# A change to a kernel

A Trainium2 kernel in raw Bass. Each change is traced through the code before it is run; then its result is given, and at the end why.

## The inputs

From the reference program:

~~~python
D_MODEL = 1024
BATCH = 1
SEQ = 512
DEPTH = 4
N_MIXERS = 3
EPS = 1e-6
N_GLA = (DEPTH + 2) // 3
N_SGU = (DEPTH + 1) // 3
N_FOX = DEPTH // 3
GLA_HEADS = 4
GLA_DK = D_MODEL // (2 * GLA_HEADS)
GLA_DV = D_MODEL // GLA_HEADS
GLA_KD = GLA_HEADS * GLA_DK
GLA_VD = GLA_HEADS * GLA_DV
GLA_RANK = 16
GLA_NORMALIZER = 16.0
GLA_CHUNK = 64
GLA_IN = 2 * GLA_KD + 2 * GLA_VD + GLA_RANK
SGU_WIDTH = D_MODEL
SGU_GROUPS = 4
SGU_GDIM = SGU_WIDTH // SGU_GROUPS
SGU_CHUNK = 128
SGU_IN = 3 * SGU_WIDTH
FOX_HEADS = 16
FOX_DH = 64
FOX_AD = FOX_HEADS * FOX_DH
FOX_BLOCK = 128
FOX_IN = 4 * FOX_AD + FOX_HEADS
FORGET_BIAS_INIT = 2.0
DEPTH_2 = 2
N_MIXERS_2 = 2
NEG_INF = -1e30
MIX_WIDTH = D_MODEL
TOK_WIDTH = 3 * MIX_WIDTH // 4
MEM_WIDTH = MIX_WIDTH // 4
DILATED_GROUPS = ((128, 1), (512, 4), (2048, 16))
ATT_HEAD_DIM = 64
ATT_HEADS = TOK_WIDTH // ATT_HEAD_DIM
HEADS_PER_GROUP = ATT_HEADS // len(DILATED_GROUPS)
BAND_BLOCK = 64
REL_BUCKETS = 32
REL_MAX_DIST = 1024
def setup_inputs(seed=0):
    out = dict(first_inputs(seed))
    for name, value in second_inputs(seed + 1).items():
        if name != "x":
            out[name + "_2"] = value
    return out
def setup_inputs(seed=0):
    import zlib
    import numpy as np
    out = dict(_drawn_inputs(seed))
    spreads = {}
    factors = {'fox_b_f': 75.176, 'dn_out_norm_2': 19.72, 'fox_g_q': 3.718, 'fox_g_k': 3.915}
    for name, (base, spread) in spreads.items():
        noise = np.random.default_rng([zlib.crc32(name.encode()), seed]).standard_normal(out[name].shape)
        drawn = base * np.exp(spread * noise) if base else spread * noise
        out[name] = jnp.asarray(drawn.astype(out[name].dtype))
    for name, factor in factors.items():
        out[name] = (out[name] * factor).astype(out[name].dtype)
    return out
~~~

## The kernel

This version passes the check below. Parts that the changes do not touch are left out, as marked.

~~~python
import itertools
from contextlib import ExitStack
import concourse.bass as bass
from concourse import mybir
F32 = mybir.dt.float32
F32R = mybir.dt.float32r
I8 = mybir.dt.int8
BF16 = mybir.dt.bfloat16
ALU = mybir.AluOpType
ACT = mybir.ActivationFunctionType
AX = mybir.AxisListType.X
P = 128
S = 512
TT = S // P
D = 1024
KT = D // P
# ... lines 17 to 24 left out
LEVELS = [1, 2, 4, 8, 16, 32, 64]
SG, SGD = 4, 256
FH, FD = 16, 64
AH, AHG = 12, 4
# ... lines 29 to 31 left out
MH, MD, ML = 4, 64, 256
NH = 6
# ... lines 34 to 41 left out
def program(nc, io, out):
    ctx = ExitStack()
    with ctx:
# ... lines 45 to 50 left out
        PS = ctx.enter_context(nc.psum_tensor("PS", [P, 8, 512], F32))
# ... lines 52 to 54 left out
        hT_hi = sb("hT_hi", [P, KT, S], F32R)
        hT_lo = sb("hT_lo", [P, KT, S], F32R)
# ... lines 57 to 89 left out
        def then_dve(ins):
            own["dve"] += 1
            ins.then_inc(dve_own, 1)
            nc.vector.wait_ge(dve_own, own["dve"])
# ... lines 94 to 159 left out
        def dve_feed(upto):
            for n in range(fed.dve, min(upto + 1, len(chunks))):
                m = width(n)
                nc.vector.wait_ge(w_hidone, n + 1)
                nc.vector.tensor_tensor(w_lo[:, n % NS, :, 0:m], w_raw[:, n % NS, :, 0:m],
                                        w_hi[:, n % NS, :, 0:m].bitcast(F32), ALU.subtract).then_inc(w_lodone, 1)
# ... lines 166 to 172 left out
        def form_pass(form, n, c, k, a_hi, a_lo, start, stop):
            if form[0] == "T":
                _, bank, at = form
                w = slice(at, at + P)
                return triple(PS[:, bank, 0:a_hi.shape[2]], w_hi[:, n % NS, k, w], w_lo[:, n % NS, k, w],
                              a_hi[:, CK * c + k, :], a_lo[:, CK * c + k, :], start, stop)
            _, bank, order, t, at, m = form
            w = slice(at, at + m)
            return triple(PS[:, bank, 0:m], order(a_hi[:, CK * c + k, :], t), order(a_lo[:, CK * c + k, :], t),
                          w_hi[:, n % NS, k, w], w_lo[:, n % NS, k, w], start, stop)
        def pe_block(b, forms, a_hi, a_lo, act_ready=None):
            if b.before:
                nc.tensor.wait_ge(ps_evac, b.before.ev)
            for c in range(b.n):
# ... lines 187 to 190 left out
                for form in forms:
                    for k in range(CK):
                        mm = form_pass(form, n, c, k, a_hi, a_lo, c == 0 and k == 0, c == b.n - 1 and k == CK - 1)
# ... lines 194 to 212 left out
        def small_dve(n, m):
# ... lines 214 to 217 left out
            nc.vector.tensor_tensor(small_lo[:, :, 0:m], small_raw[:, :, 0:m],
                                    small_hi[:, :, 0:m].bitcast(F32), ALU.subtract).then_inc(small.split, 1)
        def small_project(n, m, bank=1):
            nc.tensor.wait_ge(small.split, n + 1)
            for k in range(KT):
                mm = triple(PS[0:m, bank, :], small_hi[:, k, 0:m], small_lo[:, k, 0:m], hT_hi[:, k, :], hT_lo[:, k, :],
# ... lines 224 to 240 left out
        NCONV = CONV * 3 * NH + 1
# ... lines 242 to 438 left out
                nc.vector.wait_ge(mturned, s + 1)
                nc.vector.tensor_copy(by4(modc[:, s % 2, 1, :]), v[:, 0:2])
                nc.vector.scalar_tensor_tensor(out=by4(modc[:, s % 2, 0, :]), in0=v[:, 2:4], scalar=1.0,
                                               in1=by4(vcol("pre", KT * s)), op0=ALU.add, op1=ALU.mult).then_inc(modc_done, 1)
        operand_split = sem("operand_split")
        trans = sig("trans", "out sd sdx xn tr ev sp")
# ... lines 445 to 450 stand in the diff
        def pre_act_rows(q, xw, src, nt):
            for t in range(nt):
                nc.scalar.wait_ge(*xw(t))
                then_act(nc.scalar.activation(q.xn[:, t, :], src[:, t, :], ACT.Square, scale=float(D) ** -0.5,
                                              accum_out=q.st[:, t:t + 1]))
                nc.scalar.activation(q.st[:, 8 + t:9 + t], q.st[:, t:t + 1], ACT.Sqrt, bias=eps[:]).then_inc(q.pre.sd, 1)
# ... lines 457 to 469 left out
        def pre_dve_cols(q, a_hi, a_lo, nt):
            for k in range(KT):
                nc.vector.wait_ge(q.pre.hf, q.kb + k + 1)
                then_dve(nc.vector.tensor_copy(a_hi[:, k, :], hf[:, k % 2, 0:nt * P]))
                nc.vector.tensor_tensor(a_lo[:, k, :], hf[:, k % 2, 0:nt * P], a_hi[:, k, :].bitcast(F32),
                                        ALU.subtract).then_inc(q.pre.split, 1)
# ... lines 476 to 483 left out
        def trans_pe(cur, nxt, L):
            t_ = nc.tensor
            n0 = TT * L
            def out_pass(n, h, c, t):
                for k in range(CK):
                    mm = triple(PS[:, 2 * t + h, :], natural_tile(cur.a_hi[:, CK * c + k, :], t),
                                natural_tile(cur.a_lo[:, CK * c + k, :], t), w_hi[:, n % NS, k, :], w_lo[:, n % NS, k, :],
                                c == 0 and k == 0, c == cur.ob.nk - 1 and k == CK - 1)
                return mm
            def out_half(t, h):
                for e, (n, c) in enumerate(cur.ob.win[h]):
                    if t == 0:
                        t_.wait_ge(w_lodone, n + 1)
                        if cur.out_ready:
                            t_.wait_ge(*cur.out_ready(c))
# ... lines 499 to 508 left out
            if cur:
                early = cur.ob.body[0:4 if cur.mid else 2]
                ready, late = (z.before for z in sorted(cur.ob.half, key=lambda z: z.before.ev))
                for e, (n, h, c) in enumerate(cur.ob.body):
                    t_.wait_ge(w_lodone, n + 1)
                    if cur.out_ready:
                        t_.wait_ge(*cur.out_ready(c))
                    if e == 0:
                        t_.wait_ge(ps_evac, ready.ev)
                    if e >= len(early):
                        for t in range(TT):
# ... lines 520 to 526 stand in the diff
                        if cur.mid:
                            cur.mid()
                    if e == len(early) - 1:
                        if cur.mid:
                            if L < DEPTH:
# ... lines 532 to 539 stand in the diff
                    for h in range(2):
                        out_half(t, h)
                        if nxt and t >= 2 and h == 0:
                            turn(t - 2)
            if not nxt:
                return
            if not cur:
# ... lines 547 to 551 left out
            def unit(u, c0, c1, js=range(4)):
                for c in range(c0, c1):
                    n = b.first + c
                    t_.wait_ge(w_lodone, n + 1)
                    if nxt.halves:
                        t_.wait_ge(trans.sp, n0 + 2 * u + 2)
                        for j in js:
                            for k in range(CK):
                                o = PS[:, bank_set(b) + 2 * u + j // 2, (j % 2) * 256:(j % 2) * 256 + 256]
                                w, a = slice(j * P, j * P + P), slice(u * 256, u * 256 + 256)
                                mm = triple(o, w_hi[:, n % NS, k, w], w_lo[:, n % NS, k, w], hT_hi[:, CK * c + k, a],
                                            hT_lo[:, CK * c + k, a], c == 0 and k == 0 and j % 2 == 0,
                                            c == b.n - 1 and k == CK - 1 and j % 2 == 1)
                    else:
                        t_.wait_ge(trans.sp, n0 + u + 1)
                        for k in range(CK):
                            mm = form_pass(nxt.tok[u], n, c, k, hT_hi, hT_lo, c == 0 and k == 0, c == b.n - 1 and k == CK - 1)
# ... lines 569 to 579 left out
            else:
                unit(0, 0, 2)
                unit(1, 0, 2)
                if not cur:
# ... lines 584 to 586 left out
                if not cur:
# ... lines 588 to 592 left out
        def trans_act(cur, nxt, L):
            a = nc.scalar
            n0 = TT * L
            def squares(t):
                if t < TT - 1:
                    a.wait_ge(trans.out, (TT - 1) * (L - 1) + t + 1)
                else:
                    a.wait_ge(w_used, cur.ob.last + 1)
# ... lines 601 to 604 left out
            def xsquares(t):
                if cur:
# ... lines 607 to 625 left out
            if not nxt:
                act_feed(cur.ob.last)
# ... lines 628 to 630 left out
            if not cur:
# ... lines 632 to 658 left out
        def trans_dve(cur, nxt, L):
            v = nc.vector
            n0 = TT * L
            def post(t):
                n = n0 - TT + t
                y = (nxt.xn if nxt else tail_junk)[:, t, :]
                if t == 0:
                    v.wait_ge(*cur.g_ready)
                v.wait_ge(trans.sd, n + 1)
                then_dve(v.reciprocal(stat[:, 32 + t:33 + t], stat[:, 28 + t:29 + t]))
                for h in range(2):
                    ins = v.scalar_tensor_tensor(out=y[:, h * BW:(h + 1) * BW], in0=PS[:, 2 * t + h, :],
                                                 scalar=stat[:, 32 + t:33 + t], in1=cur.grow[:, h * BW:(h + 1) * BW],
# ... lines 672 to 678 left out
            def split(t):
# ... lines 680 to 682 left out
                then_dve(v.tensor_copy(hT_hi[:, :, ts], th))
                v.tensor_tensor(hT_lo[:, :, ts], th, hT_hi[:, :, ts].bitcast(F32), ALU.subtract).then_inc(trans.sp, 1)
            f = nxt.ins[0].first if nxt else None
            if not nxt:
                dve_feed(cur.ob.last)
# ... lines 688 to 690 left out
            if not cur:
# ... lines 692 to 714 left out
        def gla_layer(i, j):
            q = Group(gla_s)
            q.os, os_at = operand_split, KT * i
# ... lines 718 to 734 left out
            q.a_hi, q.a_lo, q.out_ready = hT_hi, hT_lo, lambda c: (q.os, os_at + CK * c + CK)
# ... lines 736 to 764 left out
            def pe():
                pe_ = nc.tensor
                def part(b, forms, c):
                    pe_.wait_ge(w_lodone, b.first + c + 1)
                    for form in forms:
                        for k in range(CK):
                            mm = form_pass(form, b.first + c, c, k, hT_hi, hT_lo, c == 0 and k == 0, c == b.n - 1 and k == CK - 1)
                    mm.then_inc(w_used, 1)
                pe_block(Q, T_forms(Q), hT_hi, hT_lo)
# ... lines 774 to 784 left out
                def finish():
                    pe_.wait_ge(q.szd, KT * (j + 1))
                    pe_mod(i + 1, (2, 3, 1))
                q.mid = finish
                def fill(u, s0, s1):
# ... lines 790 to 792 left out
                    for s in range(s0, s1):
# ... lines 794 to 796 left out
                        mm = form_pass(form, b.first + c, c, k, hT_hi, hT_lo, s == 0, s == KT - 1)
# ... lines 798 to 937 left out
            def pool():
                p = nc.gpsimd
                pool_mod(i + 1, 28)
                for h, g in heads:
                    p.wait_ge(q.b_done, g + 1)
                    bt = b_(h).rearrange("p (t s) -> p t s", t=TT)
                    for l in range(NE):
# ... lines 945 to 953 left out
                        if l == 0:
                            p.tensor_tensor(e.rearrange("p (t s) -> p t s", t=TT),
                                            bt[:, :, P - 1:P].to_broadcast([P, TT, P]), bt, ALU.subtract).then_inc(q.e, 1)
# ... lines 957 to 961 left out
                        p.tensor_tensor(ev[:, :, 1, :], bv[:, :, 1, :], ref, ALU.subtract)
                        p.tensor_tensor(ev[:, :, 0, :], ref, bv[:, :, 0, :], ALU.subtract).then_inc(q.e, 1)
# ... lines 964 to 968 left out
            def dve():
# ... lines 970 to 978 left out
                for h, g in heads:
                    then_dve(v.tensor_scalar(b_(h), PS[:, LB[h], :], vcol("b_a", GH * j + h, 1), 0.0, ALU.add, ALU.min))
                    then_dve(v.tensor_tensor(b_(h), b_(h), z_[:, h, :], ALU.subtract))
# ... lines 982 to 1005 left out
                def operand(h):
                    v.wait_ge(w_used, Z1.last + 1)
                    v.wait_ge(q.szd, KT * j + 2 * h + 2)
                    for k in (2 * h, 2 * h + 1):
                        then_dve(v.tensor_copy(hT_hi[:, k, :], r.szT[:, k, :]))
                        v.tensor_tensor(hT_lo[:, k, :], r.szT[:, k, :], hT_hi[:, k, :].bitcast(F32), ALU.subtract).then_inc(q.os, 1)
# ... lines 1012 to 1072 left out
        def sgu_layer(i, j):
            q = sig(f"sgu{j}", "bs_in ws_in ws_masked wsT wsTd st_done us mix lsd vn cst gated")
            q.os, os_at = operand_split, KT * i
# ... lines 1076 to 1088 left out
            q.a_hi, q.a_lo, q.out_ready = hT_hi, hT_lo, lambda c: (q.os, os_at + CK * c + CK)
# ... lines 1090 to 1102 left out
            def pe():
# ... lines 1104 to 1109 left out
                def part(b, c0, c1):
                    for c in range(c0, c1):
                        t_.wait_ge(w_lodone, b.first + c + 1)
                        for form in T_forms(b):
                            for k in range(CK):
                                mm = form_pass(form, b.first + c, c, k, hT_hi, hT_lo, c == 0 and k == 0, c == b.n - 1 and k == CK - 1)
                        mm.then_inc(w_used, 1)
                def finish():
                    pe_mod(i + 1, (0, 1, 2))
                q.mid = finish
                pe_block(V1, tok_forms(V1), hT_hi, hT_lo)
# ... lines 1121 to 1137 left out
                pe_block(U1, T_forms(U1), hT_hi, hT_lo)
# ... lines 1139 to 1141 left out
                pe_block(Z1, T_forms(Z1), hT_hi, hT_lo)
# ... lines 1143 to 1167 left out
            def dve():
# ... lines 1169 to 1193 left out
                for t in range(TT):
                    vt = r.v[:, t, :]
                    v.tensor_scalar(vt, vt, r.mv[:, t, 0:1], r.mv[:, t, 1:2], ALU.subtract, ALU.mult).then_inc(q.vn, 1)
# ... lines 1197 to 1224 left out
                for k in range(KT):
# ... lines 1226 to 1230 left out
                    then_dve(v.tensor_copy(hT_hi[:, k, :], u))
                    v.tensor_tensor(hT_lo[:, k, :], u, hT_hi[:, k, :].bitcast(F32), ALU.subtract).then_inc(q.os, 1)
# ... lines 1233 to 1238 left out
        def norm_heads(base, n_tiles, per, bank, banks, sums, sq, tile, gain, rows_at, spread):
            nr = per * n_tiles
            W = P // per
# ... lines 1242 to 1261 left out
            def dve():
# ... lines 1263 to 1266 left out
                v.tensor_tensor(rlo, rr, rhi.bitcast(F32), ALU.subtract).then_inc(lens.rows, 1)
# ... lines 1268 to 1272 left out
        def fox_layer(i, j):
            q = Group(fox_s)
            q.sc, q.ttr, q.ex, q.scl, q.pt, q.pts, q.pv = su.sc, su.ttr, su.ex, su.scl, su.pt, su.pts, su.pv
            q.os, os_at = operand_split, KT * i
# ... lines 1277 to 1299 left out
            q.a_hi, q.a_lo, q.out_ready = hT_hi, hT_lo, None
# ... lines 1301 to 1328 left out
            def pe():
                t_ = nc.tensor
                for n, b in list(zip(kinds, wb))[1:-1]:
                    pe_block(b, tok_forms(b) if n == 5 else T_forms(b), hT_hi, hT_lo)
                z = wb[-1]
                def chunk(c, after=lambda j: None):
                    t_.wait_ge(w_lodone, z.first + c + 1)
                    for j, form in enumerate(T_forms(z)):
                        for k in range(CK):
                            mm = form_pass(form, z.first + c, c, k, hT_hi, hT_lo, c == 0 and k == 0, c == z.n - 1 and k == CK - 1)
# ... lines 1339 to 1370 left out
                def finish():
                    pe_mod(i + 1, (0, 1, 2))
                q.mid = finish
# ... lines 1374 to 1393 left out
                def values(u):
                    for u2 in (u, u + 1):
                        h, t = units[u2]
                        t_.wait_ge(q.pts, u2 + 1)
                        if h % 2 == 0 and t == 0 and h >= 4:
                            t_.wait_ge(q.os, os_at + h // 2 - 1)
# ... lines 1400 to 1416 left out
                t_.wait_ge(q.os, os_at + KT)
# ... lines 1418 to 1473 left out
            def dve():
# ... lines 1475 to 1487 left out
                then_dve(v.tensor_tensor(r.F, r.FR[0:FH, 0, :], r.F, ALU.subtract))
# ... lines 1489 to 1498 left out
                v.tensor_tensor(tmp_r[:, 1, :], root, tmp_r[:, 0, :].bitcast(F32), ALU.subtract).then_inc(lens.rows, 1)
# ... lines 1500 to 1512 left out
                def gate(k):
                    v.wait_ge(q.pv, 2 * TT * (k + 1))
                    then_dve(v.tensor_tensor(hf[:, k % 2, :], PS[:, 5 + k % 2, :], r.szT[:, k, :], ALU.mult))
                    then_dve(v.tensor_copy(hT_hi[:, k, :], hf[:, k % 2, :]))
                    v.tensor_tensor(hT_lo[:, k, :], hf[:, k % 2, :], hT_hi[:, k, :].bitcast(F32), ALU.subtract).then_inc(q.os, 1)
# ... lines 1518 to 1651 left out
        def att_layer(l):
            q = Group(att_s)
            q.os, os_at = operand_split, KT * l
            q.st = stat
            norm_front(q, l)
            r = region("att", qk=([P, 12, S],), v=([P, TT, 3 * AHG * 64],), qm=([P, 2, S],), mk=([P, 2, ML],),
                       mv=([P, 2, ML],), B0=([P, AHG, 3 * P],), B1=([P, AHG, P],), B2=([P, AHG, P],), zero=([P, ML],),
                       oT=([P, KT, S],), P=([P, 3, 3 * P],), PT=([P, 2, 3 * P],), nd=([P, 2, AH, TT],), W=([P, TT, AH],), own=([P, TT],),
# ... lines 1660 to 1666 left out
            mem_raw = r.oT[:, 0:4, :].rearrange("p (t a) s -> p t (a s)", t=2)
            mem_n = r.oT[:, 4:8, :].rearrange("p (t a) s -> p t (a s)", t=2)
# ... lines 1669 to 1680 left out
            q.a_hi, q.a_lo, q.out_ready = hT_hi, hT_lo, lambda c: (q.os, os_at + CK * c + CK)
# ... lines 1682 to 1689 left out
            for pair in range(AH // 2):
                for t, e in itertools.product(range(TT), range(2)):
# ... lines 1692 to 1694 left out
                    if g == 0:
# ... lines 1696 to 1698 left out
                        tiles = range(lo, hi)
                    else:
                        k = ORDER[g](r.qk[rows, 6 + h // 2, :], t)
                        bias = (r.B1, r.B2)[g - 1][:, hh, :]
                        tiles = (t,)
                    units.append(Group(
                        q=ORDER[g](r.qk[rows, h // 2, :], t), k=k, n=len(tiles) * P, bias=bias, norm=False,
                        v=[r.v[:, kt, h * 64:(h + 1) * 64] for kt in tiles], rows=rows, t=t, local_pair=h // 2,
# ... lines 1707 to 1735 left out
            def pe():
                t_ = nc.tensor
                def part(b, forms, c0, c1):
                    if c0 == 0 and b.before:
                        t_.wait_ge(ps_evac, b.before.ev)
                    for c in range(c0, c1):
                        t_.wait_ge(w_lodone, b.first + c + 1)
                        for form in forms:
                            for k in range(CK):
                                mm = form_pass(form, b.first + c, c, k, hT_hi, hT_lo, c == 0 and k == 0, c == b.n - 1 and k == CK - 1)
# ... lines 1746 to 1751 left out
                pe_block(v0, [("tok", bank_set(v0) + t, NAT, t, 0, 256) for t in range(TT)], hT_hi, hT_lo)
                def fill(n, s0, s1):
# ... lines 1754 to 1758 left out
                    for s in range(s0, s1):
# ... lines 1760 to 1775 left out
                        else:
                            form = ("tok", bank, BY4, n, 0, BW) if b is v12 else ("T", bank, (n - 6) * P)
                            mm = form_pass(form, m, c, k, hT_hi, hT_lo, s == 0, s == KT - 1)
# ... lines 1779 to 1814 left out
            def act():
# ... lines 1816 to 1852 left out
                def view(w, src):
                    return natural(r.oT[:, w.local_pair, :], w.g % 3), back(src, w.g % 3)
# ... lines 1855 to 1870 left out
            def dve():
# ... lines 1872 to 1881 left out
                def lowest():
# ... lines 1883 to 1892 left out
                    for g in range(3):
                        gs = slice(g * AHG, g * AHG + AHG)
                        ins = v.tensor_tensor(r.Ex[:, :, gs], r.A[:, :, 0, gs], r.low, ALU.subtract)
# ... lines 1896 to 1906 left out
                def gate(n):
                    v.wait_ge(q.wrow, n + 1)
                    v.wait_ge(su.po, n + 1)
                    v.tensor_tensor(hf[:, n % 2, :], PS[:, 7, :], r.oT[:, n, :], ALU.mult).then_inc(q.wb, 1)
                    v.wait_ge(q.wb, n + 1)
                    then_dve(v.tensor_copy(hT_hi[:, n, :], hf[:, n % 2, :]))
                    v.tensor_tensor(hT_lo[:, n, :], hf[:, n % 2, :], hT_hi[:, n, :].bitcast(F32), ALU.subtract).then_inc(q.os, 1)
# ... lines 1914 to 1926 left out
                for n in (6, 7):
                    v.wait_ge(su.po, n + 1)
                    then_dve(v.tensor_copy(hT_hi[:, n, :], r.oT[:, n, :]))
                    v.tensor_tensor(hT_lo[:, n, :], r.oT[:, n, :], hT_hi[:, n, :].bitcast(F32), ALU.subtract).then_inc(q.os, 1)
            return Group(q=q, load=load, pe=pe, act=act, pool=pool, dve=dve)
        ffn_s = sig("ffn", "sg hid")
        def ffn_layer(l, m):
# ... lines 1934 to 1944 left out
            q.a_hi, q.a_lo, q.out_ready = r.hi, r.lo, lambda c: (q.hid, NB * m + c + 1)
# ... lines 1946 to 1949 left out
            def pe():
                for b in wb[1:]:
                    pe_block(b, T_forms(b), hT_hi, hT_lo)
# ... lines 1953 to 1963 left out
            def dve():
                v = nc.vector
                for n, b in enumerate(wb):
# ... lines 1967 to 1975 left out
                    v.tensor_tensor(r.lo[:, 2 * n:2 * n + 2, :], hf[:], hi.bitcast(F32), ALU.subtract).then_inc(q.hid, 1)
# ... lines 1977 to 1987 left out
        def dn_layer(l):
            q = sig("dn", "conv gdve gact gcol mask prep eg D Dx nt at "
                    "vte qg ti head root ve rm free")
            UN = FH * TT + AH * TT + 2 * MH * TT
            B = Group(xm=UN, pc=UN, xe=UN, te=UN, tm=UN, ym=UN, ve=0, sd=FH * TT + 2 * MH * TT,
                                rm=0, vm=0, sm=AH // 2, rr=AH // 2, os=KT * (DEPTH + 1), kte=0)
            q.xm, q.pc, q.xe, q.te, q.tm, q.ym = su.sc, su.ttr, su.ex, su.pts, su.pt, su.pv
            q.sd = su.scl
            q.vm, q.sm, q.rr, q.os, q.kte = att_s.bandm, att_s.wrow, att_s.wb, operand_split, att_s.bands
            q.pm, q.lc = att_s.e1, att_s.e2
            B.pm = B.lc = 1
# ... lines 1999 to 2004 left out
            HP = NH
            NL = len(LEVELS)
            r, f_, m_, d_ = overlays(
                "dn", dict(qkvT=([P, 3 * HP, S],), szT=([P, HP, S],), oT=([P, 2, S],), low=([P, TT, 24],),
                           par=([P, 2, 12],), z=([P, TT, 12],), g=([P, TT, 12],), beta=([P, TT, 12],), nbeta=([P, TT, 12],),
                           G=([P, 2, TT, NH],), nE=([P, 2, TT, NH],), L=([P, TT, 12],), eL=([P, TT, 12],),
                           kd=([P, TT, 12],), tri=([P, 2, P],), cm=([P, 2, P],), zr=([P, P], F32R), sums=([P, 64],),
                           ss=([P, TT, NH],), rk=([P, TT, NH],), bq=([P, TT, NH],)),
                dict(xn=([P, 2, D],), raw=([P, 2, D],)),
                dict(hi=([P, KT, ML], F32R), lo=([P, KT, ML], F32R), qm=([P, 2, S],), mk=([P, 2, ML],), mv=([P, 2, ML],), zero=([P, ML],), P=([P, 3, ML],),
                     PT=([P, 2, ML],), mst=([P, 4, 4],), squares=([P, 4, S],)),
                dict(v=([P, 2, S],), TT=([P, 2, 2, S],), AT=([P, 2, 2, S],), qg=([P, 2, S],), ks=([P, 2, S],),
                     W=([P, S],), eb=([P, S],), S=([P, 2, P],), r=([P, 2, P],), vn=([P, 2, P],), sq=([P, S],), rt=([P, TT],)))
# ... lines 2018 to 2025 left out
            sq = [m_.squares[:, n, :] for n in range(4)] + [r.oT[:, n, :] for n in range(2)] + [hf[:, n, :] for n in range(2)] + \
# ... lines 2027 to 2029 left out
            mq = mem_norm(1, mem_raw, mem_n)
            w = io["dn_w_in_2"][0]
            kinds = (5, 0, 1, 2, 3, 4, 6)
            wb = [add_block(w, [(0, 5 * BW, BW)], halves=True)] + project(w, [BW * c for c in range(5)]) + \
                 [add_block(w, [(0, 3096, 256)])]
            kv = add_block(io["mem_w_kv_2"][1], [(0, 0, BW)])
# ... lines 2036 to 2042 stand in the diff
            mem = softmax_units(mu, FH * TT + AH * TT + MH * TT, FH * TT + MH * TT, 8, Group(P=m_.P, PT=m_.PT, st=None))
            def load():
                small_load(3, g_small, 24)
                for n in range(wb[0].first, ob.first + NS):
                    sp_chunk(n)
# ... lines 2048 to 2050 left out
                for n in range(NH):
# ... lines 2052 to 2054 left out
                    for d in range(2):
                        src = bass.AP(gather.tensor, (TT * NH * d + n) * P, [[0, P], [NH * P, TT], [1, P]])
# ... lines 2057 to 2064 left out
                chunk = [[P, n]] if n > 1 else []
                return bass.AP(at.tensor, at.offset, [list(at.ap[0])] + chunk + [[2 * s, P // (2 * s)], [S + s, 2], [1, s]])
            def nth(h, lv, g):
                return 2 * ((NL - 1) * h + lv - 1) + g + 1
            def moved(h, lv, g):
                return 2 * (NL - 2) * h + 2 * (lv - 1) + g + 1
# ... lines 2071 to 2077 stand in the diff
                TTh, Tm, NT = d_.TT[:, h % 2], Tms[h % 2], NTs[h % 2]
                if hop < 2:
                    if lv == 1:
                        t_.wait_ge(q.pc, joined(h, 0))
                    else:
                        t_.wait_ge(q.pm, B.pm + moved(h, lv - 1, g))
                    for c in (2 * g, 2 * g + 1):
                        mm = t_.matmul(PS[:, g, P * (c % 2):P * (c % 2) + P], NT[:, cs(c)], mixed(Tm, lv, c), start=True, stop=True)
# ... lines 2086 to 2091 stand in the diff
                        for c in (2 * g, 2 * g + 1):
                            mm = t_.matmul(PS[:, 2 + g, P * (c % 2):P * (c % 2) + P], Lg(c), Xg(c), start=True, stop=True)
                    else:
                        t_.wait_ge(q.pc, joined(h, lv - 1, g))
                        Lg = lambda c: mixed(TTh, lv, c)
                    for c in (2 * g, 2 * g + 1):
# ... lines 2098 to 2115 left out
            def turn_pe(k):
                t_ = nc.tensor
                t_.wait_ge(q.root, 4 * k + 4)
                if k < NH - 2:
                    t_.wait_ge(q.te, B.te + k + 3)
                for c in range(TT):
                    mm = t_.transpose(PS[:, 7, cs(c)], d_.sq[:, cs(c)], ident[:])
                mm.then_inc(q.head, 1)
# ... lines 2124 to 2129 left out
            def recur_pe(h, c, hop):
                t_ = nc.tensor
                for d in range(2):
# ... lines 2133 to 2135 left out
                    if hop == 0:
# ... lines 2137 to 2142 left out
                        if c:
                            t_.wait_ge(q.sd, B.sd + j + 1)
# ... lines 2145 to 2147 left out
                    elif hop == 1:
                        if c:
                            t_.wait_ge(q.rr, B.rr + j + 1)
                        elif d == 0:
                            t_.wait_ge(q.pc, joined(h, NL - 1, 1))
                            t_.wait_ge(q.at, 2 * h + 2)
                            t_.wait_ge(q.kte, B.kte + h + 1)
                        rhs = d_.r[:, d, :] if c else d_.v[:, h % 2, cc]
                        t_.matmul(PS[:, 4 + d, P:2 * P], d_.TT[:, h % 2, 1 - d, cc], rhs, start=True, stop=True).then_inc(q.vm, 1)
                    else:
                        t_.wait_ge(q.ve, B.ve + i + 1)
# ... lines 2159 to 2164 left out
            def pe():
                t_ = nc.tensor
                def part(b, forms, c0, c1, a_hi=hT_hi, a_lo=hT_lo):
                    if c0 == 0 and b.before:
                        t_.wait_ge(ps_evac, b.before.ev)
                    for c in range(c0, c1):
                        t_.wait_ge(w_lodone, b.first + c + 1)
                        for form in forms:
                            for k in range(CK):
                                mm = form_pass(form, b.first + c, c, k, a_hi, a_lo, c == 0 and k == 0, c == b.n - 1 and k == CK - 1)
# ... lines 2175 to 2179 left out
                for b in wb[2:6]:
                    pe_block(b, T_forms(b), hT_hi, hT_lo)
# ... lines 2182 to 2184 left out
                t_.wait_ge(lens.sq, L0 + 2 * NH)
                for n in range(2 * NH):
# ... lines 2187 to 2208 left out
                for d in range(2):
                    t_.matmul(PS[:, 7, 24 * d:24 * d + 24], r.tri[:, d, :], r.g[:, :, NH * d:NH * d + NH], start=True, stop=True)
# ... lines 2211 to 2221 left out
                for h in range(NH + 1):
                    n = h + 1
                    for lv in range(1, NL):
                        for hop in range(4):
                            if h < NH:
# ... lines 2227 to 2229 left out
                            if h >= 2 and lv == 1 and hop == 1:
                                turn_pe(h - 2)
                            if n < NH:
                                if lv == 4 and hop == 2:
                                    products_pe(n, 0)
                                if lv == 5 and hop == 1:
                                    products_pe(n, 1)
                                    rows_pe(n, 0)
                                if lv == 6 and hop == 1:
# ... lines 2239 to 2247 stand in the diff
                a = nc.scalar
                for n, b in zip(kinds, wb):
                    if n == 6:
                        a.wait_ge(lens.sum, 2 * L0 + 2 * NH)
                        a.activation(sq[0], PS[:, 3, :], ACT.Copy).then_inc(lens.rows, 1)
                    act_feed(ahead(b))
# ... lines 2254 to 2271 left out
                    if n == 2:
                        a.wait_ge(ps_evac, b.ev)
                        a.wait_ge(mem_x.split, 2 * KT)
                        for m in range(2 * NH):
# ... lines 2276 to 2296 left out
                mem.act(lambda w, src: (r.oT[:, w.local_pair, :], src))
# ... lines 2298 to 2310 left out
                def upright_act(n):
                    a.wait_ge(q.tm, B.tm + n + 1)
                    a.wait_ge(q.at, 2 * n + 1)
                    a.activation(Ms[n % 2], PS[:, 7, :], ACT.Copy).then_inc(q.te, 1)
                def keys_act(n):
                    a.wait_ge(q.prep, 4 * n + 4)
                    for d in range(2):
                        kd = (r.qkvT[:, 2 * HP + n, :], d_.ks[:, n % 2, :])[d]
                        for c in range(TT):
                            ins = a.activation(kd[:, cs(c)], PS[:, 5, cs(c)], ACT.Identity,
                                               scale=r.kd[:, c, NH * d + n:NH * d + n + 1])
                    ins.then_inc(q.kte, 1)
                def recur_act(k, step):
                    for d in range(2):
                        c = step if d == 0 else TT - 1 - step
                        a.wait_ge(q.vm, B.vm + (TT * k + step) * 2 + d + 1)
                        a.activation(d_.vn[:, d, :], PS[:, 4 + d, P:2 * P], ACT.Identity,
                                     scale=r.beta[:, c, NH * d + k:NH * d + k + 1]).then_inc(q.ve, 1)
# ... lines 2329 to 2333 left out
                for h in range(NH + 1):
                    n = h + 1
                    for lv in range(1, NL):
                        if h < NH:
                            for g in range(2):
                                if lv < NL - 1:
                                    a.wait_ge(q.pc, joined(h, lv - 1, g))
                                    a.activation(Lm[:, g, :], mixed(d_.TT[:, h % 2], lv, 2 * g, 2), ACT.Copy)
                                a.wait_ge(q.xm, B.xm + nth(h, lv, g))
# ... lines 2343 to 2345 left out
                        if n < NH:
# ... lines 2347 to 2356 left out
                        if h and lv == TT:
                            a.wait_ge(q.head, 2 * h - 1)
                            if h > 1:
                                a.wait_ge(q.os, B.os + h - 1)
# ... lines 2361 to 2364 left out
            def pool():
# ... lines 2366 to 2375 left out
                for lv, s in enumerate(LEVELS):
                    lower, both = [lvl[:, n, :].rearrange("p (b h s) -> p b h s", h=2, s=s)[:, :, 0, :] for n in (NL + lv, lv)]
# ... lines 2378 to 2387 left out
                for n in range(NH):
                    if n >= 2:
                        p.wait_ge(q.xm, B.xm + nth(n - 2, NL - 1, 1))
# ... lines 2391 to 2405 left out
            def dve():
# ... lines 2407 to 2409 left out
                for n, b in zip(kinds, wb):
# ... lines 2411 to 2421 left out
                    tiles = 4 if n < 4 else 2
                    for tap in (2, 0, 1, 3, 4):
                        o = tap - CONV // 2
                        lo, hi = max(0, -o), S - max(0, o)
                        for j in range(tiles):
# ... lines 2427 to 2432 left out
                            else:
                                v.wait_ge(q.conv, step - tiles + 1)
# ... lines 2435 to 2442 left out
                for d in range(2):
                    v.tensor_tensor(r.z[:, :, NH * d:NH * d + NH], r.low[:, :, 12 * d:12 * d + NH],
                                    r.par[:, 1:2, NH * d:NH * d + NH].to_broadcast([P, TT, NH]), ALU.add).then_inc(q.gdve, 1)
# ... lines 2446 to 2452 left out
                lengths = PS[:, 2, :].rearrange("p (c a z w) -> p c a z w", c=TT, a=2, z=2)[:, :, :, :, 0:NH // 2]
# ... lines 2454 to 2457 left out
                for d in range(2):
                    ins = v.tensor_tensor(r.beta[:, :, NH * d:NH * d + NH], r.beta[:, :, NH * d:NH * d + NH], r.rk[:], ALU.mult)
# ... lines 2460 to 2464 left out
                for d in range(2):
                    ins = v.tensor_tensor(r.kd[:, :, NH * d:NH * d + NH], r.L[:, :, NH * d:NH * d + NH], r.G[:, d, :, :], ALU.subtract)
# ... lines 2467 to 2472 left out
                def decay_dve(n, d):
                    v.wait_ge(q.gr[n % 2], landed(n))
                    for c in range(TT):
                        ins = v.scalar_tensor_tensor(out=decay(n, d)[:, cs(c)], in0=gr(n, d)[:, cs(c)],
                                                     scalar=r.G[:, d, c, n:n + 1], in1=r.cm[:, d, :],
                                                     op0=ALU.subtract, op1=ALU.add)
                    ins.then_inc(q.D, 1)
                def weigh_dve(n, d):
                    W = NTs[n % 2]
                    v.wait_ge(q.Dx, 2 * n + d + 1)
                    for c in range(TT):
                        if d == 0:
                            ins = v.tensor_scalar(W[:, cs(c)], decay(n, 0)[:, cs(c)], r.nbeta[:, c, n:n + 1], None, ALU.mult)
                        else:
                            ins = v.scalar_tensor_tensor(out=W[:, cs(c)], in0=decay(n, 1)[:, cs(c)],
                                                         scalar=r.nbeta[:, c, NH + n:NH + n + 1], in1=W[:, cs(c)],
# ... lines 2489 to 2493 left out
                def queries_dve(n):
                    v.wait_ge(q.prep, 4 * n + 2)
                    for d in range(2):
                        v.tensor_tensor(d_.AT[:, n % 2, d, :], decay(n, d), PS[:, 4, :], ALU.mult).then_inc(q.at, 1)
                def neighbours_dve(n, side):
                    mask = lvl[:, 0, :].rearrange("p (b h) -> p b h", h=2).unsqueeze(1).to_broadcast([P, TT, P // 2, 2])
                    if side == 0:
                        v.wait_ge(q.ti, 2 * n + 2)
                        v.wait_ge(q.nt, n + 1)
                        into, off = d_.TT[:, n % 2], NTs[n % 2]
                    else:
                        v.wait_ge(q.te, B.te + n + 1)
                        into, off = Tms[n % 2], Ms[n % 2]
                    for e in range(2):
                        rows = into[:, e, :].rearrange("p (c b h) -> p c b h", c=TT, h=2)[:, :, :, e]
                        ins = v.copy_predicated(rows, mask[:, :, :, e], off.rearrange("p (c b h) -> p c b h", c=TT, h=2)[:, :, :, e])
                    if side:
                        ins.then_inc(q.pc, 1)
                def level_dve(h, lv):
                    s = LEVELS[lv]
                    mask = lvl[:, lv, :].rearrange("p (b h s) -> p b h s", h=2, s=s).unsqueeze(1).to_broadcast([P, 2, P // (2 * s), 2, s])
                    for g in range(2):
                        v.wait_ge(q.ym, B.ym + nth(h, lv, g))
                        new = [PS[:, 2 + g, m:m + 256].rearrange("p (c b h s) -> p c b h s", c=2, h=2, s=s) for m in (0, 256)]
                        if lv < NL - 1:
                            v.copy_predicated(mixed(Tms[h % 2], lv, 2 * g, 2), mask, new[0]).then_inc(q.pm, 1)
                        v.copy_predicated(mixed(d_.TT[:, h % 2], lv, 2 * g, 2), mask, new[1]).then_inc(q.pc, 1)
                def residual_dve(k, step):
                    for d in range(2):
                        c = step if d == 0 else TT - 1 - step
                        v.wait_ge(q.rm, B.rm + ((TT - 1) * k + step - 1) * 2 + d + 1)
                        v.scalar_tensor_tensor(out=d_.r[:, d, :], in0=PS[:, 4 + d, 0:P], scalar=r.nE[:, d, c, k:k + 1],
                                               in1=d_.v[:, k % 2, cs(c)], op0=ALU.mult, op1=ALU.add).then_inc(q.rr, 1)
                def state_dve(k, step):
                    for d in range(2):
                        c = step if d == 0 else TT - 1 - step
                        j = ((TT - 1) * k + step) * 2 + d
                        v.wait_ge(q.sm, B.sm + j + 1)
# ... lines 2532 to 2534 left out
                        else:
                            v.wait_ge(q.sd, B.sd + j - 1)
                            v.scalar_tensor_tensor(out=d_.S[:, d, :], in0=d_.S[:, d, :],
                                                   scalar=r.eL[:, c, NH * d + k:NH * d + k + 1], in1=new,
                                                   op0=ALU.mult, op1=ALU.add).then_inc(q.sd, 1)
                def gate_dve(k, part):
# ... lines 2541 to 2550 left out
                    elif part == 2:
                        v.wait_ge(q.head, 2 * k + 2)
                        v.scalar_tensor_tensor(out=gated, in0=PS[:, 7, :], scalar=conv_cols[:, NCONV - 1:NCONV],
                                               in1=gated, op0=ALU.mult, op1=ALU.mult).then_inc(q.free, 1)
                    else:
# ... lines 2556 to 2562 stand in the diff
                    weigh_dve(0, d)
                keys_dve(0)
                queries_dve(0)
                for side in range(2):
                    neighbours_dve(0, side)
                for h in range(NH + 1):
                    n, k = h + 1, h - 1
                    for lv in range(1, NL):
# ... lines 2571 to 2574 left out
                        if n < NH:
                            if lv == 2 or lv == 3:
                                decay_dve(n, lv - 2)
                            if lv == 4 or lv == 5:
                                weigh_dve(n, lv - 4)
                            if lv == 5:
# ... lines 2581 to 2604 stand in the diff
                 lambda: dn_layer(6), lambda: ffn_layer(7, 1)]
        layers = []
        for n, layer in enumerate(LAYER):
            if n == DEPTH:
                first.close()
                grow.row = sb("grow_row", [P, D])
# ... lines 2611 to 2685 left out
~~~

## The check

Each version is built for the chip and then run in the instruction-level simulator with its race detector on. The run must end, and the outputs must be finite and agree with the reference within bounds. A version can fail by a data race, a semaphore race, a deadlock, NaN or inf, wrong values, a read of memory that it has not written, or a refusal by the build. The simulator fills memory that was never written with NaN and refuses most reads of bytes that still belong to an earlier tile.

## Change 1, to the kernel above

~~~diff
--- before.py
+++ after.py
@@ -445,6 +445,7 @@
         def norm_front(q, m):
             sides.n, sides.last = 0, [None, None]
             q.i, q.st, q.mid, q.mod_bank = m, stat, None, 2 if m in (0, 3) else 0
+            q.tiles, q.rest = ((2, 3), (0, 1)), None
             q.region_free = (trans.tr, TT * (m + 1))
         def wide(k):
             return PS[:, k, 0:2 * P]
@@ -520,7 +521,7 @@
                             mm = out_pass(n, h, c, t)
                         mm.then_inc(w_used, 1)
                     else:
-                        for t in (2, 3):
+                        for t in cur.tiles[0]:
                             out_pass(n, h, c, t)
                     if e == 1:
                         t_.wait_ge(ps_evac, late.ev)
@@ -532,8 +533,10 @@
                                 pe_mod_turn(L, cur.mod_bank)
                                 t_.wait_ge(modc_done, L + 1)
                             t_.wait_ge(*cur.g_ready)
+                        if cur.rest:
+                            t_.wait_ge(*cur.rest)
                         for n, h, c in early:
-                            for t in (0, 1):
+                            for t in cur.tiles[1]:
                                 mm = out_pass(n, h, c, t)
                             mm.then_inc(w_used, 1)
                 for t in range(TT):
@@ -2036,7 +2039,8 @@
             ob = add_out(io["dn_w_out_2"][0])
             q.ins, q.ob, q.halves, q.tok = wb, ob, True, None
             q.modulated, q.scale, q.bias = None, vcol("mix_pre", KT), None
-            q.a_hi, q.a_lo, q.out_ready = hT_hi, hT_lo, None
+            q.a_hi, q.a_lo, q.out_ready = hT_hi, hT_lo, lambda c: (q.os, B.os + (2, 4, KT, KT)[c])
+            q.tiles, q.rest = ((0, 1), (2, 3)), (q.os, B.os + KT)
             q.grow, q.g_ready = grow.row, (grow.landed, 16 * (l - DEPTH + 1))
             g_small = w.rearrange("(k p) n -> p k n", p=P)[:, :, 3072:3096]
             mu = memory_units(m_)
@@ -2071,7 +2075,9 @@
             def left(h, lv, g):
                 return 2 * (NL - 2) * h + 2 * (lv - 1) + g + 1
             def joined(h, lv, g=0):
-                return B.pc + (2 * NL - 1) * h + (2 * lv + g if lv else 1)
+                if lv == 0:
+                    return B.pc + (2 * NL - 1) * h + (-1 if h else 1)
+                return B.pc + (2 * NL - 1) * h + 2 * lv + g + (lv == NL - 1 and h < NH - 1)
             def invert_pe(h, lv, hop):
                 t_ = nc.tensor
                 g = hop % 2
@@ -2086,6 +2092,8 @@
                     mm.then_inc(q.xm, 1)
                 else:
                     t_.wait_ge(q.xe, B.xe + nth(h, lv, g))
+                    if h and lv == 1:
+                        t_.wait_ge(q.pc, joined(h - 1, NL - 1, g))
                     Xg = lambda c: X[:, g, P * (c % 2):P * (c % 2) + P]
                     if lv < NL - 1:
                         Lg = lambda c: Lm[:, g, P * (c % 2):P * (c % 2) + P]
@@ -2239,9 +2247,9 @@
                                     rows_pe(n, 1)
                         if n < NH and lv == 5:
                             upright_pe(n)
-                    if h == NH:
-                        turn_pe(h - 1)
-                t_.wait_ge(q.os, B.os + KT)
+                def finish():
+                    turn_pe(NH - 1)
+                q.mid = finish
             def conv_done(n):
                 return 20 * (n + 1) if n < 4 else 90
             def act():
@@ -2556,7 +2564,8 @@
                         v.wait_ge(q.free, k + 1)
                         then_dve(v.tensor_copy(hT_hi[:, k, :], gated))
                         v.tensor_tensor(hT_lo[:, k, :], gated, hT_hi[:, k, :].bitcast(F32), ALU.subtract).then_inc(q.os, 1)
-                        v.wait_ge(q.os, B.os + k + 1)
+                        if k < NH - 1:
+                            v.wait_ge(q.os, B.os + k + 1)
                 for d in range(2):
                     decay_dve(0, d)
                 for d in range(2):
@@ -2581,24 +2590,23 @@
                                 keys_dve(n)
                             if lv == 6:
                                 neighbours_dve(n, 0)
+                                neighbours_dve(n, 1)
                         if h < NH:
                             level_dve(h, lv)
                         if h and lv < TT:
                             state_dve(k, lv - 1)
+                        if h == NH and 3 <= lv <= TT:
+                            then_dve(v.tensor_copy(hT_hi[:, 3 + lv, :], r.oT[:, lv - 3, :]))
+                            v.tensor_tensor(hT_lo[:, 3 + lv, :], r.oT[:, lv - 3, :], hT_hi[:, 3 + lv, :].bitcast(F32),
+                                            ALU.subtract).then_inc(q.os, 1)
                         if h and lv == 5:
                             gate_dve(k, 0)
-                        if n < NH:
-                            if lv == 5:
-                                queries_dve(n)
-                            if lv == 6:
-                                neighbours_dve(n, 1)
+                        if n < NH and lv == 5:
+                            queries_dve(n)
                         if h and lv == 6:
                             gate_dve(k, 1)
                 for part in (2, 3):
                     gate_dve(NH - 1, part)
-                for n in range(2):
-                    then_dve(v.tensor_copy(hT_hi[:, 6 + n, :], r.oT[:, n, :]))
-                    v.tensor_tensor(hT_lo[:, 6 + n, :], r.oT[:, n, :], hT_hi[:, 6 + n, :].bitcast(F32), ALU.subtract).then_inc(q.os, 1)
             return Group(q=q, load=load, pe=pe, act=act, pool=pool, dve=dve)
         LAYER = [lambda: gla_layer(0, 0), lambda: sgu_layer(1, 0), lambda: fox_layer(2, 0),
                  lambda: gla_layer(3, 1), lambda: att_layer(4), lambda: ffn_layer(5, 0),
~~~

### Trace

1. Hunks in order.
- `norm_front`: adds `q.tiles = ((2, 3), (0, 1))` and `q.rest = None`.
- `trans_pe`: first early tiles become `cur.tiles[0]`, later ones `cur.tiles[1]`, with an optional wait on `cur.rest`.
- `dn_layer` setup: `out_ready` becomes `(2, 4, KT, KT)[c]` over `q.os`; tiles become (0,1) then (2,3); `rest` is `B.os + KT`.
- `joined`: renumbered.
- `invert_pe`: new `q.pc` wait at `h and lv == 1`, hops 2 and 3 (banks 2, 3).
- dn `pe`: the last `turn_pe` moves into `q.mid`; the `q.os` wait goes.
- `gate_dve`: the last self-wait goes.
- DVE loop: `neighbours_dve(n, 1)` moves ahead of `level_dve(h, 6)`; the copies of `r.oT` into `hT` slots 6 and 7 move to `h == NH`, lv 3 and 4.

2. Defaults. Do other layers change? The default yields (2,3), then (0,1), and `rest` None skips the wait. For layers that call `norm_front`, the code is as before. `ffn_layer`'s early lines are left out, so its call is not visible. dn assigns both fields explicitly.

3. `q.pc` counting, NL = 7. DVE increments once in `neighbours_dve(n, 1)` and once per (lv, g) in `level_dve`, so 13 per head.
- Head 0: neighbours 1; lv 1 gives 2, 3; lv 5 gives 10, 11. Then neighbours of head 1 gives 12, and lv 6 gives 13, 14.
- `joined(0,1,0)` = 2; `joined(0,5,1)` = 11; `joined(1,0)` = 13 - 1 = 12; `joined(0,6,0)` = 12 + 0 + 1 = 13; `joined(0,6,1)` = 14. All agree.
- Head 1, lv 1: next counts 15, 16; the formula gives 13 + 2 = 15. Agrees.
- Middle, head 3: neighbours at 38, lv 6 of head 2 at 39, 40, lv 1 of head 3 at 41; formula 39 + 2 = 41.
- Last, head 5: lv 6 has no following neighbours; count 65 + 12 = 77, 78; the term `h < NH - 1` is false, giving 77 and 78.
All increments come from one in-order engine, so no wait can be met by a different set.

4. The head h inversion may now begin before `level_dve(h-1, 6)`. Does it overwrite banks 2 and 3 early? Hops 0 and 1 write banks 0 and 1; their ACT readers were finished when hops 2 and 3 of (h-1, 6) waited `q.xe`. Hops 2 and 3 now wait `joined(h - 1, NL - 1, g)`, which is exactly the DVE read of bank 2+g. For h = 1, g = 1 that is 14, the right count.

5. Is `Lm` overwritten early? ACT at (h,1) waits `joined(h, 0, g)`, after `level_dve(h-1, 5)`, which waited `q.ym` of lv 5, and lv 5 holds the last `Lm` reads. `X[:, g]` is rewritten after `q.xm` of (h,1,g); that matmul follows the last X readers on TensorE, and the Trainium skill's TensorE page says matmuls start and complete in program order. Both hold.

6. Can the moved `neighbours_dve(n, 1)` hang? It waits `q.te >= B.te + n + 1`. `upright_act` waits `q.tm` and `q.at >= 2n+1`. `q.at` comes from `queries_dve(n)` at lv 5, still ahead of lv 6 on DVE. `upright_pe(n)` is issued at the end of lv 5 on PE. ACT at (h,6) needs only `q.xm`, which rests on `q.pm` of lv 5. Nothing printed there needs `level_dve(h, 6)`. The exact ACT slot is left out, but neither lv 5 nor lv 6 makes a cycle on the printed waits. It writes `Tms[n % 2]` while `level_dve(h, 6)` writes `TT[h % 2]`; distinct. The `q.ti >= 2n + 2` wait stays just before it, in side 0.

7. Moved oT copies. lv 3 reads `oT[:, 0]` into slot 6, lv 4 reads `oT[:, 1]` into slot 7: the same mapping as the removed loop. `mem.act` wrote oT before ACT's head loop, and DVE has since waited `q.te` from later ACT work. `then_dve` orders hi before lo. Slots 6 and 7 were read by the projections, as were slots 0 to 4 (already overwritten by earlier gates), and DVE has since waited `q.ym` in `level_dve(5, 6)`, which covers TensorE's earlier reads.

8. `q.os` order. Are the first four increments gates 0 to 3? `gate_dve(k, 3)` for the earlier heads is called from the left-out lines; ACT's wait `q.os >= B.os + h - 1` at lv 4 places gate h-2 by then. Gate 3 thus lies in h = 5, before any copy. Waits at 2 and 4 are sound. Chunks 2 and 3 wait for KT = 8, the total of six gates and two copies, so their relative order does not matter there.

9. Output start. `cur.mid` is now set, so `early` is `body[0:4]`. At e = 0 and 1 PE writes tiles 0 and 1, banks 2t+h in 0 to 3. Banks 2 and 3 were last read by `level_dve(5, 6)`, awaited through `joined(h, NL - 1, 1)` in `recur_pe(5)`; banks 0 and 1 through `q.xe`. `turn_pe` uses bank 7, `residual_dve` banks 4 and 5. Tiles 2 and 3 (banks 4 to 7) come after `rest`, all eight splits, hence after gate 5 has read bank 7.

10. Does the delayed `turn_pe(NH - 1)` form a cycle? It is issued after the e = 1 pass. Gate 5 needs `q.head` from it; os 8 needs gate 5. So e = 0 and 1 must not need os 8. The body order is left out: chunk-major gives c = 0, 0; half-major c = 0, 1. Both wait for at most 4, met before gate 5. Had the body begun with c = 2 it would hang, but `start` at c == 0 calls for chunk 0 first.

11. These passes also wait `w_lodone, n + 1` for the first two out chunks. DVE stands in `gate_dve(5, 2)` until the turn, so those splits must be done inside dn's `dve()`, not in `trans_dve`. The feeding lines are left out; `load` brings chunks up to `ob.first + NS` and ACT feeds `ahead(b)`, which fits splits made ahead. It cannot be closed from the print.

12. With `mid` set, PE also waits `g_ready`, `grow.landed >= 48`, before releasing the early weights; `L < DEPTH` is false for L = 7, so no modulation. The row's DMA issue is left out; if SP issued it behind out chunks needing `w_used`, it would hang. No printed line shows that.

13. Removed waits. The dn `q.os` wait is replaced by `out_ready` and `rest`. The last gate self-wait protected `gated`; any next-layer overwrite follows the output, which waited os 8. That order is kept through PE.

14. Weighing: counts, banks and operand order agree. The remaining danger is a hang from unseen weight feeding or grow row issue (steps 11 and 12). The riskiest new access is the early write of banks 2 and 3 by hops 2 and 3, closed by `t_.wait_ge(q.pc, joined(h - 1, NL - 1, g))`. The forecast is a pass.

Verdict before the run: it passes the check (chance of passing: 76 in 100).

### Result

The version passed the check.

## Why change 1 passed

A near version failed with a data race:

~~~text
PsumBankConflict: PSUM bank conflict (core 0): PE WRITE(PS) and the earlier DVE READ(PS) both use PSUM bank 2, partitions 0-31, and nothing orders them: the earlier instruction is DVE instruction #1915 and engine PE is only synchronized with DVE instructions through #1914.
Prior Instruction I-22163 : DVE CopyPredicated wait:S[su_pv]>=155 out=[dt.float32@dn_TT_set:[[2048, 128], [128, 2], [576, 2], [1, 64]]] in=[dt.int8@lvl_set+768:[[1792, 128], [0, 2], [1, 128]], dt.float32@PS_set+1280:[[4096, 128], [1, 256]]]  update:S[su_ttr]++1
[cut]
~~~

From that version to this one:

~~~diff
--- before.py
+++ after.py
@@ -2093,4 +2093,6 @@
                 else:
                     t_.wait_ge(q.xe, B.xe + nth(h, lv, g))
+                    if h and lv == 1:
+                        t_.wait_ge(q.pc, joined(h - 1, NL - 1, g))
                     Xg = lambda c: X[:, g, P * (c % 2):P * (c % 2) + P]
                     if lv < NL - 1:
~~~

The easiest place to break is bank 2 and bank 3 at the change of heads. `neighbours_dve(n, 1)` now runs before `level_dve(h, 6)`, so its `q.pc` increment no longer implies that level 6 has been read. Under the old `joined`, head 1 waited for count 14, after the level-6 increments 12 and 13. Now `joined(1, 0)` is 12, and the level-6 reads of head 0 raise `q.pc` to 13 and 14.

Hops 2 and 3 of head 1's first level write the same banks. What holds is `t_.wait_ge(q.pc, joined(h - 1, NL - 1, g))`: 13 before bank 2, 14 before bank 3.

The near version differs only by lacking those two lines. Its message names a PE write of bank 2 against DVE #1915, reading `PS_set+1280`, which is bank 2, column 256. That instruction's `S[su_pv]>=155` is 144 + 11, so head 0, level 6, g = 0. PE was synchronized through #1914, likely the moved neighbours copy. The message states the rule as applied: same bank, same partitions, no order. The Trainium skill's PSUM page gives it for the chip too, by bank and quadrant. A chip was not run.

The trace in hindsight. The forecast was right. Step 4 decided it: it named the bank 2 and 3 overwrite and the exact wait, and step 3 recounts correctly (12, then 13 and 14; last head 77 and 78). Steps 11 and 12 rested on left-out weight feeding and the grow row's issue; the pass shows no hang there in the simulator. Step 10 left the body order open; the pass rules out an order that hangs. Step 8's place for gates 0 to 3 leaned on left-out calls, inferred from ACT's wait; gate 4's place against the moved copies was not examined, and the pass shows no fault from it.

To carry over. When a producer's signal is moved ahead of other work on its engine, check which earlier PSUM reads the old wait covered by position, and confirm that each later write of those banks is still ordered after them, by its own wait or by an earlier one of its engine.
